# A change to a kernel

A Trainium2 kernel in raw Bass. Each change is traced through the code before it is run; then its result is given, and at the end why.

## The inputs

From the reference program:

~~~python
D_MODEL = 1024
BATCH = 1
SEQ = 1024
DEPTH = 2
DEC_BATCH = 8
DEC_SEQ = 8
PAST_LEN = 8192
PAGE_SIZE = 128
N_MIXERS = 2
N_ATT_LAYERS = (DEPTH + 1) // 2
N_DN_LAYERS = DEPTH // 2
EPS = 1e-6
N_HEADS = 8
HEAD_DIM = D_MODEL // N_HEADS
N_KV_HEADS = 2
GROUP = N_HEADS // N_KV_HEADS
ATT_WIDTH = N_HEADS * HEAD_DIM
IDX_HEADS = 8
IDX_DIM = 64
TOPK_MAX = 256
Q_BLOCK = 128
ATT_SIZES = (ATT_WIDTH, N_KV_HEADS * HEAD_DIM, N_KV_HEADS * HEAD_DIM, IDX_HEADS * IDX_DIM, IDX_DIM, IDX_HEADS, ATT_WIDTH)
ATT_IN = 2 * ATT_WIDTH + 2 * N_KV_HEADS * HEAD_DIM + IDX_HEADS * IDX_DIM + IDX_DIM + IDX_HEADS
DN_HEADS = 8
DN_DK = 128
DN_DV = 128
DN_WIDTH = DN_HEADS * DN_DV
CONV_W = 4
CONV_DIM = 2 * DN_HEADS * DN_DK + DN_WIDTH
CHUNK = 64
DN_IN = CONV_DIM + DN_WIDTH + 2 * DN_HEADS
kernel_name = 'dsa_gated_deltanet_hybrid_step'
_drawn_inputs = setup_inputs
def setup_inputs(seed: int = 0) -> dict:
    key = jax.random.key(seed)
    ks = jax.random.split(key, 24)
    n_pages = PAST_LEN // PAGE_SIZE
    n_pool = (5 * DEC_BATCH * n_pages) // 4
    def nrm(k, shape, scale=1.0):
        return scale * jax.random.normal(k, shape, jnp.float32)
    page_table = jax.random.permutation(ks[7], n_pool)[: DEC_BATCH * n_pages].reshape(DEC_BATCH, n_pages).astype(jnp.int32)
    dt = jnp.exp(jax.random.uniform(ks[20], (N_DN_LAYERS, DN_HEADS), jnp.float32, np.log(1e-3), np.log(1e-1)))
    return {
        'x_prompt': nrm(ks[0], (BATCH, SEQ, D_MODEL)),
        'x_sample': nrm(ks[1], (DEC_BATCH, DEC_SEQ, D_MODEL)),
        'cache_k': nrm(ks[2], (n_pool, PAGE_SIZE, N_ATT_LAYERS, N_KV_HEADS, HEAD_DIM)),
        'cache_v': nrm(ks[3], (n_pool, PAGE_SIZE, N_ATT_LAYERS, N_KV_HEADS, HEAD_DIM)),
        'cache_idx_k': nrm(ks[4], (n_pool, PAGE_SIZE, N_ATT_LAYERS, IDX_DIM)),
        'state_dn_S': nrm(ks[5], (DEC_BATCH, N_DN_LAYERS, DN_HEADS, DN_DK, DN_DV), 0.1),
        'state_dn_conv': nrm(ks[6], (DEC_BATCH, N_DN_LAYERS, CONV_W - 1, CONV_DIM)),
        'page_table': page_table,
        'att_norm': 1.0 + nrm(ks[8], (N_ATT_LAYERS, D_MODEL), 0.05),
        'att_w_in': nrm(ks[9], (N_ATT_LAYERS, D_MODEL, ATT_IN), D_MODEL ** -0.5),
        'att_q_gain': 1.0 + nrm(ks[10], (N_ATT_LAYERS, HEAD_DIM), 0.05),
        'att_k_gain': 1.0 + nrm(ks[11], (N_ATT_LAYERS, HEAD_DIM), 0.05),
        'att_ik_gain': 1.0 + nrm(ks[12], (N_ATT_LAYERS, IDX_DIM), 0.05),
        'att_w_out': nrm(ks[13], (N_ATT_LAYERS, ATT_WIDTH, D_MODEL), ATT_WIDTH ** -0.5),
        'dn_norm': 1.0 + nrm(ks[14], (N_DN_LAYERS, D_MODEL), 0.05),
        'dn_w_in': nrm(ks[15], (N_DN_LAYERS, D_MODEL, DN_IN), D_MODEL ** -0.5),
        'dn_conv_w': nrm(ks[16], (N_DN_LAYERS, CONV_W, CONV_DIM), CONV_W ** -0.5),
        'dn_A_log': jnp.log(jax.random.uniform(ks[17], (N_DN_LAYERS, DN_HEADS), jnp.float32, 1.0, 16.0)),
        'dn_dt_bias': dt + jnp.log(-jnp.expm1(-dt)),
        'dn_o_gain': 1.0 + nrm(ks[18], (N_DN_LAYERS, DN_DV), 0.05),
        'dn_w_out': nrm(ks[19], (N_DN_LAYERS, DN_WIDTH, D_MODEL), DN_WIDTH ** -0.5),
    }
def setup_inputs(seed=0):
    import zlib
    import numpy as np
    out = dict(_drawn_inputs(seed))
    spreads = {}
    factors = {'att_q_gain': 8.0}
    for name, (base, spread) in spreads.items():
        noise = np.random.default_rng([zlib.crc32(name.encode()), seed]).standard_normal(out[name].shape)
        drawn = base * np.exp(spread * noise) if base else spread * noise
        out[name] = __import__('jax').numpy.asarray(drawn.astype(out[name].dtype))
    for name, factor in factors.items():
        out[name] = (out[name] * factor).astype(out[name].dtype)
    return out
~~~

## The kernel

This version passes the check below. Parts that the changes do not touch are left out, as marked.

~~~python
from contextlib import ExitStack
import numpy as np
import concourse.bass as bass
from concourse import mybir
F32 = mybir.dt.float32
I32 = mybir.dt.int32
U32 = mybir.dt.uint32
ALU = mybir.AluOpType
ACT = mybir.ActivationFunctionType
AX = mybir.AxisListType
P = 128
DM = 1024
KT = DM // P
SEQ = 1024
NT = SEQ // P + 1
ROWS = NT * P
DB, DS = 8, 8
# ... lines 18 to 22 left out
H, G, HD = 8, 2, 128
# ... lines 24 to 27 left out
NB = SEQ // P
# ... lines 29 to 36 left out
GROUPS = ((2, 3), (4, 5, 6, 7))
SEARCH = [(group, k) for group in GROUPS for k in range(32 + len(group))]
# ... lines 39 to 45 stand in the diff
SEQ_ORDER = (0, 1, 4, 5, 2, 3, 6, 7)
NGI = PAST // (KEYS * P)
RING = 8
FRONT = {"tri": "c_tri", "blk": "c_blk", "m1c": "c_m1", "m2c": "c_m2", "lev": "c_lev", "bsel": "c_bsel", "i16": "c_i16", "b16": "c_b16"}
def cols(n):
    return slice(0, NS) if n == 0 else slice(NS + (n - 1) * P, NS + n * P)
def rows(n):
    return slice(0, NS if n == 0 else P)
# ... lines 54 to 63 left out
    def link(ins):
        n[0] += 1
        ins.then_inc(sem, 1)
        eng.wait_ge(sem, n[0])
# ... lines 68 to 73 left out
def prompt_topk(keep, junk, dve, link):
    def block(i):
        return keep["key_mask"][:, KM[i]:KM[i + 1]]
    cnt, rej, cand, room = (keep[k] for k in ("bs_cnt", "bs_rej", "bs_cand", "bs_room"))
# ... lines 78 to 89 left out
    def bit(group, k):
# ... lines 91 to 95 left out
        else:
# ... lines 97 to 99 left out
            nxt = 1 << (b - 1) if b else 0
# ... lines 101 to 122 left out
        self.keep, self.group, self.junk, self.sums, self.late, self.limit, self.nxt = keep, group, junk, sums, late, limit, nxt
# ... lines 124 to 165 left out
    d, keep = env["dram"], env["keep"]
# ... lines 167 to 170 left out
        def sb(name, shape, dt=F32):
            return ctx.enter_context(nc.sbuf_tensor(name, shape, dt))
        def sem(name):
            return new_sem(nc, env, "ix_" + name)
# ... lines 175 to 200 left out
        ident, xnT, ikT, iw_nat, key_mask = (keep[k] for k in ("ident", "xnT", "ikT", "iw_nat", "key_mask"))
# ... lines 202 to 206 left out
        xg_ok, ssx_ok, rsx_ok, tp_done, tp_evac = (sem(s) for s in ("xg_ok", "ssx_ok", "rsx_ok", "tp_done", "tp_evac"))
# ... lines 208 to 528 left out
    rows = d["cache_idx_k"].rearrange("n (j r) l e -> (n j) (r l e)", r=KEYS)
# ... lines 530 to 535 left out
    d, keep = env["dram"], env["keep"]
# ... lines 537 to 541 left out
        def sb(name, shape, dt=F32):
            return ctx.enter_context(nc.sbuf_tensor(name, shape, dt))
        def sem(name):
            return new_sem(nc, env, name)
# ... lines 546 to 673 left out
def head_project(nc, env, between):
    d, keep = env["dram"], env["keep"]
    m, NC, ACC = NT, 5, 6
    QK = (H + G) * HD
    with ExitStack() as ctx:
        def sb(name, shape, dt=F32):
            return ctx.enter_context(nc.sbuf_tensor(name, shape, dt))
        def sem(name):
            return new_sem(nc, env, "hp_" + name)
        wo = keep["wo"][:].rearrange("p h n -> p (h n)")
# ... lines 684 to 697 left out
        sums, late, limit, nxt = (sb(k, [P, 4]) for k in ("sign_sums", "too_high", "sign_limit", "next_float"))
        tpb = ctx.enter_context(nc.psum_tensor("tpb", [P, 2, 4, P], F32))
        acc = ctx.enter_context(nc.psum_tensor("acc", [P, ACC, 512], F32))
        ident, xnT, wa, kT, kTn, v_nat, rsx = (keep[k] for k in ("ident", "xnT", "w_kvq", "kT", "kT_new", "v_nat", "rsx"))
        wa_in, wb_in = env["wa_in"], [sem(f"wb_in{c}") for c in range(3)]
        const_in, gains_ok, pool_chain, qsc_ok = sem("const_in"), sem("gains_ok"), sem("pool_chain"), sem("qsc_ok")
        tp_done, tp_evac, mm_done, raw_ok, ssh_ok, rsh_ok, acc_rd, nat_ok = (
            sem(s) for s in ("tp_done", "tp_evac", "mm_done", "raw_ok", "ssh_ok", "rsh_ok", "acc_rd", "nat_ok"))
# ... lines 706 to 714 left out
        at = {q: k for k, q in enumerate(seq)}
# ... lines 716 to 797 left out
            def bank(n, c):
                k = at[n, c]
                if k >= ACC:
                    before = seq[k - ACC]
                    if before in raw_at:
                        pe.wait_ge(raw_ok, raw_at[before])
                    else:
                        pe.wait_ge(acc_rd, gate_at[before])
                return k
# ... lines 807 to 965 left out
        def _(dve):
            toplink = env["topk_chain"]["link"]
            topk, first = prompt_topk(keep, junk, dve, toplink), TOPK_IN["heads"][0]
# ... lines 969 to 1006 left out
def selection_homes(home):
    rows, at = {}, 4224
# ... lines 1009 to 1012 left out
        rows[name] = v if dt is F32 else v.bitcast(dt)
        at += width
    return rows
def extraction(env, sem):
    keep = env["keep"]
    scores, top_v, top_i = keep["scores"], keep["top_v"], keep["top_i"]
    state = {}
    def run(dve, first, last):
        link = state.setdefault("link", chain(dve, sem))
        for n in range(first, last):
# ... lines 1023 to 1026 left out
            elif n % 3 == 1:
# ... lines 1028 to 1031 left out
def prompt_attend(nc, env, between):
    d, keep = env["dram"], env["keep"]
# ... lines 1034 to 1040 stand in the diff
            return ctx.enter_context(nc.sbuf_tensor(name, shape, dt))
        def sem(name):
            return new_sem(nc, env, name)
        q, gate, x, og = (keep["first_blk"][k] for k in ("q", "gate", "x", "og"))
        lm = sb("lm", [P, LR, SEQ])
        nmx = sb("nmx_blk", [P, H])
# ... lines 1047 to 1053 stand in the diff
        nxt, ss, rss = keep["dn_ahead"], keep["dn_ss"], keep["dn_rs"]
        mhalf = sb("mhalf_pa", [P, 1])
        x1_in, ss_ok, rs_ok, xn_ok = [env["stores"]["dx_in0"], env["stores"]["dx_in1"]], *(env["stores"][k] for k in ("dss_ok", "drs_ok", "dxn_ok"))
        heads_out = [env["stores"][f"st{u}"] for u in range(2)]
        gx_in = sem("gx_in")
        half_ok = sem("half_pa")
        once = env["stores"]["pa_once"]
        q_in = [env["first_blk"][0], env["first_blk"][3]]
        g_in, xb_in = ([env["first_blk"][k], sem(t)] for k, t in ((1, "g_in1"), (2, "xb_in1")))
# ... lines 1063 to 1068 stand in the diff
        o_done = sem("ob_done")
        o_taken = sem("ob_taken")
        og_ok, og_last, ri_ok = sem("og_ok"), sem("og_last"), sem("ri_ok")
        pch = sem("pool_chain_pa")
        LAST_HALF = 2 * NB - 1
        y_out = [env["stores"][f"y1_out{u}"] for u in range(2)]
        dv = sem("dve_chain_pa")
        uses = [("l", 0), ("l", 1)]
        turns = []
        for s in range(NH + 1):
            i, h = divmod(s, H)
            if s + 2 < NH:
# ... lines 1081 to 1088 stand in the diff
        tp_at, n = {}, 0
        for t in turns:
            tp_at[t] = n
# ... lines 1092 to 1097 stand in the diff
        @block.sync
        def _(sp):
            def rows(i):
                return slice((i + 1) * P, (i + 2) * P)
            def load_q(i):
                sp.dma_start(q[:, i % 2, :, :].rearrange("p a b -> p (a b)"), d["qT_d"][rows(i), :]).then_inc(q_in[i % 2], 16)
            def load_gate(i):
                sp.dma_start(gate[:, i % 2, :], d["gate_d"][rows(i), :]).then_inc(g_in[i % 2], 16)
            def load_x(i):
                sp.dma_start(x[:, i % 2, :], d["x_all"][rows(i), :]).then_inc(xb_in[i % 2], 16)
            for rows_out, tile in env["last_heads"]:
                sp.dma_start(rows_out, tile).then_inc(heads_out[0], 16)
            sp.wait_ge(heads_out[0], 16 * (4 * (NT // 2) + 1))
            sp.wait_ge(heads_out[1], 16 * 4 * (NT // 2))
            load_gate(1)
# ... lines 1113 to 1142 stand in the diff
                v = og[:, i % 2, 512 * u:512 * (u + 1)]
                if u == 0:
                    pool.wait_ge(g_in[i % 2], 16 * (i // 2 + 1))
                pool.wait_ge(o_taken, 4 * k + 4)
# ... lines 1147 to 1150 left out
            def rms(t):
# ... lines 1152 to 1162 stand in the diff
                n = at[u]
                if n >= 2:
                    kind, k = uses[n - 2]
                    pe.wait_ge(lm_ok if kind == "l" else y_ok, k + 1)
                return ring[:, n % 2, :]
            def logits(hc):
# ... lines 1169 to 1171 left out
                dst = claim(("l", hc))
# ... lines 1173 to 1176 left out
            def turn(t, src, count):
                for n in range(0, count, 4):
                    b = tp_at[t] + n // 4
                    if b >= 2:
                        pe.wait_ge(tp_evac, b - 1)
# ... lines 1182 to 1187 left out
            def weigh(hc):
                g = hc % H // GRP
# ... lines 1190 to 1195 stand in the diff
                ins.then_inc(o_done, 1)
            def turn_out(i):
                pe.wait_ge(og_ok, min(2 * (i + 1), LAST_HALF))
# ... lines 1199 to 1213 stand in the diff
                i, h = divmod(hc, H)
                if hc + 2 < NH:
# ... lines 1216 to 1229 stand in the diff
                h, w = hc % H, tiles(hc) * P
# ... lines 1231 to 1233 left out
            def evac(t, count, dst):
                for n in range(0, count, 4):
                    b, m = tp_at[t] + n // 4, min(4, count - n)
                    act.wait_ge(tp_done, b + 1)
                    out, src = dst[:, n:n + m, :].rearrange("p a b -> p (a b)"), tpb[:, b % 2, 0:m, :].rearrange("p a b -> p (a b)")
# ... lines 1239 to 1247 stand in the diff
                if i >= 2 and h == 0:
                    act.wait_ge(tp_done, turned(("og", i - 2)))
                act.copy(og[:, i % 2, h * HD:(h + 1) * HD], ops[:, hc % 2, 0:HD]).then_inc(o_taken, 1)
            exps(0)
            for hc in range(NH):
                i, h = divmod(hc, H)
                if i >= 1 and h == OG_AT:
                    out_turned(i - 1)
                if hc + 1 < NH:
                    exps(hc + 1)
                if i == SQUARE_AT and h in (6, 7):
                    t = h - 6
                    act.wait_ge(x1_in[t], 16)
                    if t == 1:
                        act.wait_ge(ss_ok, 1)
# ... lines 1263 to 1271 stand in the diff
            link = chain(dve, dv)
# ... lines 1273 to 1279 stand in the diff
                    dve.wait_ge(exp_ok, hc - H + 1)
                dve.tensor_tensor_reduce(lm[:, hc % LR, 0:w], ring[:, at["l", hc] % 2, 0:w], key_mask[:, KM[i]:KM[i] + w],
# ... lines 1282 to 1288 left out
            def normed(hc):
                i, h = divmod(hc, H)
                if hc == 4 * LAST_HALF:
                    dve.wait_ge(og_ok, LAST_HALF - 1)
                    dve.wait_ge(g_in[i % 2], 16 * (i // 2 + 1))
                dve.wait_ge(exp_ok, hc + 1)
                link(dve.reciprocal(ri[:, h:h + 1], rs[:, h:h + 1]))
# ... lines 1296 to 1316 stand in the diff
                    normed(hc - 2)
                elif hc >= 2 and (hc - 2) % 4 == 3:
                    inverse((hc - 2) // 4)
                if i == NORM_AT and h in (6, 7):
                    t = h - 6
# ... lines 1322 to 1332 stand in the diff
        for n, (key, reader) in enumerate(uses):
            seen[id(reader)] = seen.get(id(reader), 0) + 1
            self.at[key], self.turn[key] = n, seen[id(reader)]
    def slot(self, key):
        return self.at[key] % self.size
    def claim(self, pe, key):
        n = self.at[key]
        if n >= self.size:
            before, reader = self.uses[n - self.size]
            pe.wait_ge(reader, self.turn[before])
        return n % self.size
    def filled(self, key):
        return self.at[key] + 1
KR, EARLY_KEYS = 8, 4
# ... lines 1347 to 1349 left out
def gather_keys_of(pool, env, j):
    keep = env["keep"]
    rows = keep["scores"][:, 0:512 * KR].rearrange("p (r c e) -> p r c e", c=2, e=256)
# ... lines 1353 to 1357 left out
def dn_inputs(nc, env, between):
    d, keep = env["dram"], env["keep"]
# ... lines 1360 to 1362 left out
    with ExitStack() as ctx:
        def sb(name, shape, dt=F32):
            return ctx.enter_context(nc.sbuf_tensor(name, shape, dt))
        def sem(name):
            return new_sem(nc, env, name)
        wz_rest = keep["home"][:, 0:KT * 528].rearrange("p (k n) -> p k n", k=KT)
        baT = sb("ba_turned", [P, 2 * P])
        ahead = keep["dn_ahead"]
# ... lines 1371 to 1379 left out
        acc = ctx.enter_context(nc.psum_tensor("acc_dn", [P, 6, 512], F32))
        ba, al, dtb, w_ch, cw_n = (keep[k] for k in ("ba", "a_log", "dt_bias", "w_ch", "conv_w_nat"))
        junk = w_ch[:, WR, :, :].rearrange("p k n -> p (k n)")
        once = sem("dn_once")
        wz_in = [env["stores"]["wz_in0"], sem("wz_in1"), sem("wz_in2")]
        x_in = [env["stores"]["dx_in0"], env["stores"]["dx_in1"], sem("dx_in2")]
        y_out = [env["stores"][f"y1_out{u}"] for u in range(2)]
        ss_ok, rs_ok, xn_ok = (env["stores"][k] for k in ("dss_ok", "drs_ok", "dxn_ok"))
        tp_done, tp_evac = sem("dtp_done"), sem("dtp_evac")
# ... lines 1389 to 1392 left out
        prod, sa_ok, sb_ok, t_ok, p1_ok, p5_ok, u1_ok, u2_ok, c22_ok, c12_ok, c21_ok = (
            sem("dz_" + k) for k in ("prod", "sa_ok", "sb_ok", "t_ok", "p1_ok", "p5_ok", "u1_ok", "u2_ok", "c22_ok", "c12_ok", "c21_ok"))
        st = [env["stores"][f"z_out{u}"] for u in range(2)]
        PAIRS, PRODUCTS = NB // 2, 7
        half1, half2 = slice(0, 4), slice(4, 8)
        w0, w1 = keep["w_z0"][:], wz_rest[:, :, 0:512]
        b11, b12, b21, b22 = w0[:, half1, :], w1[:, half1, :], w0[:, half2, :], w1[:, half2, :]
        T1, T2, T3, T4 = (keep["w_kvq"][:].rearrange("p k n -> p (k n)")[:, 2048 * k:2048 * (k + 1)].rearrange("p (k n) -> p k n", k=4) for k in range(4))
        room = keep["w_out_s"][:].rearrange("p h n -> p (h n)")
        S1, S2, S3, S4 = (room[:, 512 * k:512 * (k + 1)].rearrange("p (k n) -> p k n", k=4) for k in range(4))
        p1, p5, u1, u2 = (room[:, 2048 + 512 * k:2048 + 512 * (k + 1)] for k in range(4))
        def made(p, r):
            return PRODUCTS * (p - 1) + r + 1
        def gated(n):
            return 2 * n + 2 if n < 2 else 4 * (n // 2) + 3 + n % 2
        def bank(p, k):
            return acc[:, 3 * ((p - 1) % 2) + k, :]
# ... lines 1410 to 1416 left out
        def _(sp):
            def rows(n):
                return slice((n + 1) * P, (n + 2) * P)
            def load(n):
                sp.wait_ge(y_out[n % 2], 16 * (n // 2 + 1))
                sp.dma_start(x[n % XR], d["y1_d"][rows(n), :]).then_inc(x_in[n % XR], 16)
            def load_w(c):
# ... lines 1424 to 1430 stand in the diff
            sp.dma_start(go[:], d["dn_o_gain"][0:1, :].partition_broadcast(P)).then_inc(once, 16)
            sp.dma_start(al[:], d["dn_A_log"][0:1, :].partition_broadcast(P)).then_inc(once, 16)
            sp.dma_start(dtb[:], d["dn_dt_bias"][0:1, :].partition_broadcast(P)).then_inc(once, 16)
# ... lines 1434 to 1436 left out
            def store(n):
                sp.wait_ge(gz_ok, n + 1)
                sp.dma_start(d["z_d"][rows(n), :], gz[:, n % 2, :]).then_inc(st[n % 2], 16)
# ... lines 1440 to 1487 left out
        def _(pe):
# ... lines 1489 to 1502 left out
            def product(dst, left, right, first, last):
                for k in range(4):
                    ins = pe.matmul(dst, left[:, k, :], right[:, k, :], start=(first and k == 0), stop=(last and k == 3), skip_group_check=True)
                ins.then_inc(prod, 1)
# ... lines 1507 to 1565 left out
            def evac(n):
                for u in range(2):
                    act.wait_ge(tp_done, 2 * n + u + 1)
                    act.copy(xT[:, 4 * u:4 * u + 4, n * P:(n + 1) * P], tpb[:, u, :, :]).then_inc(tp_evac, 1)
# ... lines 1570 to 1621 left out
        def _(dve):
# ... lines 1623 to 1648 left out
            def sums_a(p):
# ... lines 1650 to 1654 left out
                link(dve.tensor_tensor(S1, tokens(n + 1, half1), tokens(n + 1, half2), ALU.add))
                dve.tensor_tensor(S2, S1, tokens(n, half1), ALU.subtract).then_inc(sa_ok, 1)
            def sums_b(p):
                n = 2 * p
                if p >= 2:
                    dve.wait_ge(prod, made(p - 1, 5))
                dve.wait_ge(sa_ok, p)
                dve.tensor_tensor(S3, tokens(n, half1), tokens(n + 1, half1), ALU.subtract)
                dve.tensor_tensor(S4, tokens(n, half2), S2, ALU.subtract).then_inc(sb_ok, 1)
# ... lines 1664 to 1670 stand in the diff
                dve.tensor_tensor(T4, T2, b21, ALU.subtract).then_inc(t_ok, 1)
                dve.wait_ge(t_ok, 1)
            def part1(p):
                dve.wait_ge(p1_ok, p)
                if p >= 2:
                    dve.wait_ge(c12_ok, p - 1)
                dve.tensor_tensor(u1, p1, bank(p, 1), ALU.add).then_inc(u1_ok, 1)
            def part2(p):
# ... lines 1679 to 1687 left out
            def out12(p):
                dve.wait_ge(prod, made(p, 5))
                dve.wait_ge(u1_ok, p)
                dve.tensor_tensor(th[:, 0, 512:1024], u1, bank(p, 2), ALU.add).then_inc(c12_ok, 1)
            def out21(p):
                dve.wait_ge(prod, made(p, 6))
                dve.tensor_tensor(th[:, 1, 0:512], u2, bank(p, 0), ALU.subtract).then_inc(c21_ok, 1)
# ... lines 1695 to 1745 left out
        ins = dve.tensor_scalar(found[:, g, :], sel["pg2"], float(n), sel["ptf"][:, n:n + 1], ALU.is_equal, ALU.mult)
# ... lines 1747 to 1753 left out
def conv_attend(nc, env, between):
    d, keep = env["dram"], env["keep"]
    ident, xT, kTn, cw, og = (keep[k] for k in ("ident", "xT", "kT_new", "conv_w", "og_s"))
# ... lines 1757 to 1759 left out
    NCH = CONV // P
# ... lines 1761 to 1769 left out
    PAIRS = NCH // 2
    PRODUCTS = 7
# ... lines 1772 to 1784 left out
    def made(i, r):
        return PRODUCTS * (i - 1) + r + 1
    with ExitStack() as ctx:
        def sb(name, shape, dt=F32):
            return ctx.enter_context(nc.sbuf_tensor(name, shape, dt))
        def sem(name):
            return new_sem(nc, env, name)
# ... lines 1792 to 1795 left out
        sums = sb("weight_sums", [P, 4, 4, P])
# ... lines 1797 to 1823 left out
        wo = [keep["w_out_s"][:], keep["scores"][:, 0:H * 512].rearrange("p (h n) -> p h n", h=H)]
# ... lines 1825 to 1835 left out
        acc2 = ctx.enter_context(nc.psum_tensor("acc_ch2", [P, 512], F32))
        bank = (acc[:, 0, :], acc[:, 1, :], acc2[:])
# ... lines 1838 to 1843 left out
        half1, half2 = slice(0, 4), slice(4, 8)
        b11, b21, b22 = xT[:, half1, 0:512], xT[:, half2, 0:512], xT[:, half2, 512:1024]
        t1x, t2x, t3x = keep["w_out_s"][:, half1, :], keep["w_out_s"][:, half2, :], xT[:, half1, 512:1024]
        S1, S2, S3, S4 = (sums[:, k, :, :] for k in range(4))
        w_in, cw_in = env["w_ch_in"] + [sem("w_ch3_in")], env["cw_in"]
        prod, p1_ok, p5_ok, c11_ok, s12_ok, s34_ok, t_ok, u1_ok, u2_ok, c22_ok, c12_ok, c21_ok = (
            sem("st_" + s) for s in ("prod", "p1_ok", "p5_ok", "c11_ok", "s12_ok", "s34_ok", "t_ok", "u1_ok", "u2_ok", "c22_ok", "c12_ok", "c21_ok"))
# ... lines 1851 to 2028 left out
            def product(i, r, dst, left, right, first, last):
                for k in range(4):
                    ins = pe.matmul(dst, left[:, k, :], right[:, k, :], start=(first and k == 0), stop=(last and k == 3), skip_group_check=True)
                ins.then_inc(prod, 1)
                beside(pair_point(i, r))
# ... lines 2034 to 2109 left out
            def out11(i):
                act.wait_ge(prod, made(i, 3))
                act.wait_ge(conv_ok, 2 * i - 1)
                act.copy(xp[:, 0, 3:3 + 512], bank[0]).then_inc(c11_ok, 1)
# ... lines 2114 to 2220 left out
            def part1(i):
                dve.wait_ge(p1_ok, i)
                if i >= 2:
                    dve.wait_ge(c12_ok, i - 1)
                dve.tensor_tensor(u1[:], p1[:], bank[1], ALU.add).then_inc(u1_ok, 1)
            def part2(i):
                dve.wait_ge(prod, made(i, 4))
                if i >= 2:
                    dve.wait_ge(c21_ok, i - 1)
                dve.tensor_tensor(u2[:], p1[:], bank[1], ALU.add).then_inc(u2_ok, 1)
            def out22(i):
                dve.wait_ge(p5_ok, i)
                dve.wait_ge(u2_ok, i)
                dve.wait_ge(tail_ok, 2 * i)
                dve.wait_ge(conv_ok, 2 * i)
                dve.tensor_tensor(xp[:, 1, 3 + 512:], u2[:], p5[:], ALU.add).then_inc(c22_ok, 1)
            def out12(i):
                dve.wait_ge(prod, made(i, 5))
                dve.wait_ge(u1_ok, i)
                dve.wait_ge(tail_ok, 2 * i - 1)
                dve.wait_ge(conv_ok, 2 * i - 1)
                dve.tensor_tensor(xp[:, 0, 3 + 512:], u1[:], bank[2], ALU.add).then_inc(c12_ok, 1)
            def out21(i):
                dve.wait_ge(prod, made(i, 6))
                dve.tensor_tensor(xp[:, 1, 3:3 + 512], u2[:], bank[0], ALU.subtract).then_inc(c21_ok, 1)
# ... lines 2246 to 2297 left out
            def gated(t):
                dve.wait_ge(ot_done, t + 1)
                for g in range(G):
                    hh = slice(g * GRP, (g + 1) * GRP)
                    ins = dve.tensor_tensor(og[:, hh, t * QT:(t + 1) * QT], lgt[:, g * HD:(g + 1) * HD].rearrange("p (q h) -> p h q", h=H)[:, hh, :],
                                            gT[g][:, :, t * QT:(t + 1) * QT], ALU.mult)
                ins.then_inc(o_ok, 1)
# ... lines 2305 to 2371 left out
def dn_sample(nc, env):
    d, keep = env["dram"], env["keep"]
    ident, cw = keep["ident"], keep["conv_w"]
    NCH = CONV // P
# ... lines 2376 to 2380 left out
    with ExitStack() as ctx:
        def sb(name, shape, dt=F32):
            return ctx.enter_context(nc.sbuf_tensor(name, shape, dt))
        def sem(name):
            return new_sem(nc, env, "sm_" + name)
# ... lines 2386 to 2414 left out
        acc = ctx.enter_context(nc.psum_tensor("acc_s", [P, 2, 512], F32))
        cbp = ctx.enter_context(nc.psum_tensor("cb_ps", [P, 2, 512], F32))
        beta, g = keep["beta"], keep["g"]
        once = sem("once")
# ... lines 2419 to 2603 left out
            def gated(n):
                cs = slice(n * CG, (n + 1) * CG)
                dve.wait_ge(tanh_ok, n + 1)
                dve.scalar_tensor_tensor(y[:, cs, :], thc[:, cs, :], 1.0, y[:, cs, :], ALU.add, ALU.mult).then_inc(silu_ok, 1)
# ... lines 2608 to 2639 left out
def dn_scan(nc, env):
    d, keep = env["dram"], env["keep"]
# ... lines 2642 to 2644 left out
    with ExitStack() as ctx:
        def sb(name, shape, dt=F32):
            return ctx.enter_context(nc.sbuf_tensor(name, shape, dt))
        def sem(name):
            return new_sem(nc, env, "sc_" + name)
        wo = keep["home"][:].rearrange("p (h n) -> p h n", h=H)
# ... lines 2651 to 2665 left out
        LN = H * NB
# ... lines 2667 to 2669 left out
        prod = sb("blk_prod", [LN, 512])
# ... lines 2671 to 2691 left out
        ogT = sb("ogT_dn", [P, H, P])
# ... lines 2693 to 2701 left out
        PA = ctx.enter_context(nc.psum_tensor("PA", [P, 4, 512], F32))
        PB = ctx.enter_context(nc.psum_tensor("PB", [P, 3, 512], F32))
        PY = ctx.enter_context(nc.psum_tensor("PY", [P, 512], F32))
# ... lines 2705 to 2725 left out
        PAIRS = DB // 2
# ... lines 2727 to 3122 left out
            def turned(n):
                for r in range(2):
                    rb.claim(pe, ("oT", n, r))
                    pe.wait_ge(og_ok if r else half_ok, n + 1)
                    for h in range(HG):
                        ins = pe.transpose(b4(("oT", n, r))[:, h, :], o[:, HG * r + h, :], ident[:])
                    ins.then_inc(fb, 1)
# ... lines 3130 to 3345 left out
            def turned(n):
                for r in range(2):
                    if n == NT - 1:
                        act.wait_ge(fa, ra.filled(("oT", n, r)))
                        act.copy(ogT[:, hs(r), :], a4(("oT", n, r))).then_inc(a_act, 1)
                        continue
                    act.wait_ge(fb, rb.filled(("oT", n, r)))
                    act.copy(ogT[:, hs(r), :], b4(("oT", n, r))).then_inc(b_act, 1)
# ... lines 3354 to 3568 left out
            def sums(n):
                for r in range(2):
                    dve.wait_ge(fb, rb.filled(("oi", n, r)))
                    if n == 0:
                        dve.wait_ge(qs_ok, r + 1)
                    else:
                        dve.wait_ge(b_act, rb.turn["qS", n, r])
                    dve.tensor_tensor(o[:, hs(r), :], b4(("oi", n, r)), qs[:, hs(r), :], ALU.add).then_inc(b_dve, 1)
# ... lines 3577 to 3683 left out
    q, hh = p // 8, p % 8
# ... lines 3685 to 3700 left out
def build(nc, d):
    with ExitStack() as ctx:
        def sb(name, shape, dt=F32, c=ctx):
            return c.enter_context(nc.sbuf_tensor(name, shape, dt))
        keep = {"ident": sb("ident", [P, P]), "beta": sb("beta", [P, NT, H]), "g": sb("g", [P, NT, H])}
        stores = {k: ctx.enter_context(nc.semaphore(k)) for k in (
            "st0", "st1", "ik_out0", "ik_out1", "ik_out2", "iwl_out", "pa_once", "wz_in0", "dx_in0", "dx_in1", "dss_ok", "drs_ok", "dxn_ok", "wo_s_in0", "wo_s_in1", "xs_in", "dg_in", "ws_in0", "ws_in1", "ws_in2", "ys_done", "front_in", "q1_in", "gy1_in", "ss_in", "nbs_out", "extract", "y1_out0", "y1_out1", "z_out0", "z_out1",
            "qkv_out0", "qkv_out1", "qkv_out2", "qkv_out3", "qkv_out4", "qkv_out5", "nb_out", "y2_out0", "y2_out1", "s_out")}
        env = {"dram": d, "keep": keep, "stores": stores, "sems": []}
# ... lines 3710 to 3712 left out
            keep[name] = late.enter_context(nc.sbuf_tensor(name, shape, dt, side="right"))
# ... lines 3714 to 3738 left out
            keep["wo"] = sb("w_out_att", [P, H, DM], F32, att)
# ... lines 3740 to 3742 left out
                keep[name] = ahead_rows.enter_context(nc.sbuf_tensor(name, shape, F32, side="right"))
# ... lines 3744 to 3753 left out
        ring = keep["S_s"][:].rearrange("p a b -> p (a b)")
# ... lines 3755 to 3784 left out
    ins = {k: v for k, v in a.items() if k not in ("x_sample", "x_prompt")}
# ... lines 3786 to 3810 left out
~~~

## The check

Each version is built for the chip and then run in the instruction-level simulator with its race detector on. The run must end, and the outputs must be finite and agree with the reference within bounds. A version can fail by a data race, a semaphore race, a deadlock, NaN or inf, wrong values, a read of memory that it has not written, or a refusal by the build. The simulator fills memory that was never written with NaN and refuses most reads of bytes that still belong to an earlier tile.

## Change 1, to the kernel above

~~~diff
--- before.py
+++ after.py
@@ -39,7 +39,7 @@
 TOPK_IN = {"index": (0, 3), "index_late": (3, 6), "sample_scores": (6, 40), "heads": (34 + 32, len(SEARCH))}
 SIGN_FROM = 40 - 34
 NX = 3 * TOPK // 8
-NX_P, NX_B = 55, 93
+NX_P, NX_L, NX_B = 55, 91, 93
 NX_C = 0
 WR = 3
 KEYS, RPG = 16, 8
@@ -1034,7 +1034,10 @@
     ident, kT, v_nat, key_mask, wo = (keep[k] for k in ("ident", "kT", "v_nat", "key_mask", "wo"))
     NH = NB * H
     LR = 3
-    OG_AT, Y_AT, RES_AT = 3, 4, 5
+    OG_AT, Y_AT = 3, 6
+    PAIRS = NB // 2
+    ORDER = ("11", "S2", "S1", "12", "S3", "S4", "22")
+    LAST_ORDER = ("11", "12", "S2", "S1", "S3", "S4", "22")
     SQUARE_AT, NORM_AT = 3, 6
     with ExitStack() as ctx:
         def sb(name, shape, dt=F32):
@@ -1047,7 +1050,14 @@
         rs = sb("rs_blk", [P, H])
         ri = sb("ri_blk", [P, H])
         pT = sb("pT_blk", [P, 2, NB, P])
-        ogT = sb("ogT_blk", [P, H, P])
+        room = keep["xnT"][:].rearrange("p k n -> p (k n)")
+        ogT = [sb("ogT_blk", [P, H, P])[:], room[:, 7680:8704].rearrange("p (h q) -> p h q", h=H)]
+        T1, T2, T4 = (room[:, 2048 * k:2048 * (k + 1)].rearrange("p (h n) -> p h n", h=4) for k in range(3))
+        S1, S2 = (room[:, 6144 + 512 * k:6144 + 512 * (k + 1)].rearrange("p (h q) -> p h q", h=4) for k in range(2))
+        uv = room[:, 7168:7680]
+        half1, half2 = slice(0, 4), slice(4, 8)
+        b11, b12, b21, b22 = (wo[:, hh, 512 * c:512 * (c + 1)] for hh in (half1, half2) for c in range(2))
+        a11, a12, a21, a22 = (ogT[t][:, hh, :] for t in range(2) for hh in (half1, half2))
         ring = ctx.enter_context(nc.psum_tensor("ring", [P, 2, SEQ], F32))
         tpb = ctx.enter_context(nc.psum_tensor("tp_blk", [P, 2, 4, P], F32))
         ops = ctx.enter_context(nc.psum_tensor("o_blk", [P, 2, 512], F32))
@@ -1063,6 +1073,8 @@
         ring_done = sem("ring_done")
         lm_ok = sem("lm_ok")
         y_ok = sem("y_ok")
+        prod, t_ok, s_ok, s4_ok, s_last, s4_last, p1_ok, u1_ok, u2_ok, c11_ok, c12_ok, c22_ok, px12, pxu2 = (
+            sem("yp_" + t) for t in ("prod", "t_ok", "s_ok", "s4_ok", "s_last", "s4_last", "p1_ok", "u1_ok", "u2_ok", "c11_ok", "c12_ok", "c22_ok", "px12", "pxu2"))
         exp_ok = sem("p_ok")
         tp_done = sem("tpb_done")
         tp_evac = sem("tpb_evac")
@@ -1081,8 +1093,8 @@
                 uses.append(("l", s + 2))
             if (h == OG_AT and 1 <= i) or s == NH:
                 turns.append(("og", i - 1 if s < NH else NB - 1))
-            if (h == Y_AT and 1 <= i) or s == NH:
-                uses.append(("y", i - 1 if s < NH else NB - 1))
+            if (h == Y_AT and i in (2, 4, 6)) or s == NH:
+                uses.append(("y", i // 2 - 1))
             if s < NH:
                 turns.append(("p", s))
         at = {u: n for n, u in enumerate(uses)}
@@ -1092,6 +1104,14 @@
             n += 2 if t[0] == "og" else (t[1] // H + 4) // 4
         def tiles(hc):
             return hc // H + 1
+        def made(p, name):
+            return 7 * p + (ORDER if p < PAIRS - 1 else LAST_ORDER).index(name) + 1
+        def bank(p, k):
+            return ring[:, at["y", p] % 2, 512 * k:512 * (k + 1)] if k < 2 else ops[:, 0, :]
+        def blocks_before(hc):
+            return sum(H * i + Y_AT <= hc for i in (2, 4, 6))
+        def part(t, c):
+            return x[:, t % 2, 512 * c:512 * (c + 1)]
         def turned(t):
             return tp_at[t] + (2 if t[0] == "og" else (tiles(t[1]) + 3) // 4)
         block = ctx.enter_context(nc.Block())
@@ -1113,30 +1133,51 @@
             load_x(1)
             for i in range(NB):
                 if i + 2 < NB:
-                    sp.wait_ge(ring_done, at["l", i * H + H - 1] + 1)
+                    sp.wait_ge(ring_done, i * H + H)
                     load_q(i + 2)
                     sp.wait_ge(og_ok, 2 * (i + 1))
                     load_gate(i + 2)
-                if i == NB - 1:
-                    env["last_rows"] = x[:, i % 2, :]
-                    continue
-                sp.wait_ge(y_ok, i + 1)
-                sp.dma_start(d["y1_d"][(i + 1) * P:(i + 2) * P, :], x[:, i % 2, :]).then_inc(y_out[i % 2], 16)
-                if i + 2 < NB:
-                    sp.wait_ge(y_out[i % 2], 16 * (i // 2 + 1))
-                    load_x(i + 2)
-                if i == 0:
-                    sp.wait_ge(heads_out[0], 16 * (4 * (NT // 2 + 1) + 1))
-                if i < 2:
-                    sp.dma_start(nxt[:, i, :], d["y1_d"][rows(i), :]).then_inc(x1_in[i], 16)
+                if i % 2 == 1 and i < NB - 1:
+                    sp.wait_ge(y_ok, i // 2 + 1)
+                    for t in (i - 1, i):
+                        sp.dma_start(d["y1_d"][rows(t), :], x[:, t % 2, :]).then_inc(y_out[t % 2], 16)
+                    if i == 1:
+                        sp.wait_ge(heads_out[0], 16 * (4 * (NT // 2 + 1) + 1))
+                    for t in (i - 1, i):
+                        sp.wait_ge(y_out[t % 2], 16 * (t // 2 + 1))
+                        load_x(t + 2)
+                        if t < 2:
+                            sp.dma_start(nxt[:, t, :], d["y1_d"][rows(t), :]).then_inc(x1_in[t], 16)
                 if i == NORM_AT - 2:
                     sp.wait_ge(ss_ok, 2)
                     sp.dma_start(nxt[:, 2, :], d["dn_norm"][0:1, :].partition_broadcast(P)).then_inc(gx_in, 16)
                     sp.dma_start(keep["w_z0"][:], d["dn_w_in"].rearrange("l (k p) n -> p (l k) n", p=P)[:, :, CONV:CONV + 512]).then_inc(env["stores"]["wz_in0"], 16)
+            env["last_rows"] = x
         @block.gpsimd
         def _(pool):
             link = chain(pool, pch)
             link(pool.memset(mhalf[:], -0.5))
+            def sums(p):
+                pool.wait_ge(tp_evac, turned(("og", 2 * p + 1)))
+                if p >= 1:
+                    pool.wait_ge(prod, 7 * p)
+                link(pool.tensor_tensor(S1, a21, a22, ALU.add))
+                pool.tensor_tensor(S2, S1, a11, ALU.subtract)
+                pool.tensor_tensor(a21, a11, a21, ALU.subtract).then_inc(s_ok, 1)
+            def rows_out(p):
+                a, b = 2 * p, 2 * p + 1
+                for t in (a, b):
+                    pool.wait_ge(xb_in[t % 2], 16 * (p + 1))
+                pool.wait_ge(u1_ok, p + 1)
+                pool.tensor_tensor(part(a, 1), part(a, 1), uv, ALU.add).then_inc(px12, 1)
+                if p < PAIRS - 1:
+                    pool.wait_ge(s_ok, p + 1)
+                    pool.wait_ge(prod, made(p, "S2"))
+                    pool.tensor_tensor(S2, a12, S2, ALU.subtract).then_inc(s4_ok, 1)
+                pool.wait_ge(u2_ok, p + 1)
+                pool.wait_ge(c22_ok, p + 1)
+                pool.tensor_tensor(part(b, 1), part(b, 1), uv, ALU.add)
+                pool.tensor_tensor(part(b, 0), part(b, 0), uv, ALU.add).then_inc(pxu2, 1)
             def gated(k):
                 i, u = divmod(k, 2)
                 hh = slice(4 * u, 4 * u + 4)
@@ -1152,11 +1193,27 @@
                 pool.wait_ge(ss_ok, t + 1)
                 link(pool.tensor_scalar(ss[:, t, :], ss[:, t, :], 1.0 / DM, EPS, ALU.mult, ALU.add))
                 pool.tensor_tensor(rss[:, t, :], ss[:, t, :], mhalf[:], ALU.pow).then_inc(rs_ok, 1)
-            for k in range(LAST_HALF):
+            pool.wait_ge(once, 32)
+            link(pool.tensor_tensor(T1, b12, b11, ALU.subtract))
+            gated(0)
+            gated(1)
+            pool.tensor_tensor(T2, b22, T1, ALU.subtract).then_inc(t_ok, 1)
+            gated(2)
+            gated(3)
+            sums(0)
+            pool.tensor_tensor(b12, b22, b12, ALU.subtract).then_inc(t_ok, 1)
+            pool.wait_ge(t_ok, 2)
+            pool.tensor_tensor(T4, T2, b21, ALU.subtract).then_inc(t_ok, 1)
+            for k in range(4, LAST_HALF):
                 gated(k)
+                if k % 4 == 0:
+                    rows_out(k // 4 - 1)
+                if k % 4 == 3:
+                    sums(k // 4)
                 if k == 2 * SQUARE_AT + 2:
                     rms(0)
                     rms(1)
+            rows_out(PAIRS - 1)
         @block.tensor
         def _(pe):
             def claim(u):
@@ -1190,6 +1247,8 @@
                 pe.wait_ge(tp_evac, turned(("p", hc)))
                 if hc >= 2:
                     pe.wait_ge(o_taken, hc - 1)
+                if hc % 2 == 0 and blocks_before(hc):
+                    pe.wait_ge(c12_ok, blocks_before(hc))
                 for k in range(tiles(hc)):
                     ins = pe.matmul(ops[:, hc % 2, 0:HD], pT[:, hc % 2, k, :], v_nat[:, k + 1, g * HD:(g + 1) * HD],
                                     start=(k == 0), stop=(k == tiles(hc) - 1))
@@ -1199,15 +1258,37 @@
                 if i == NB - 1:
                     pe.wait_ge(og_last, 4)
                 turn(("og", i), og[:, i % 2, :], H)
-            def out_proj(i):
-                dst = claim(("y", i))
-                pe.wait_ge(tp_evac, turned(("og", i)))
-                if i == 0:
-                    pe.wait_ge(once, 32)
-                for a in range(0, DM, 512):
-                    for h in range(H):
-                        ins = pe.matmul(dst[:, a:a + 512], ogT[:, h, :], wo[:, h, a:a + 512], start=(h == 0), stop=(h == H - 1))
-                ins.then_inc(ring_done, 1)
+            def product(p, name):
+                last = p == PAIRS - 1
+                if name == "11":
+                    claim(("y", p))
+                    pe.wait_ge(tp_evac, turned(("og", 2 * p if last else 2 * p + 1)))
+                    dst, left, right, first, end = bank(p, 0), a11, b11, True, False
+                elif name == "S2":
+                    pe.wait_ge(s_last if last else s_ok, 1 if last else p + 1)
+                    pe.wait_ge(t_ok, 1)
+                    dst, left, right, first, end = bank(p, 1), S2, T2, True, True
+                elif name == "S1":
+                    pe.wait_ge(o_taken, NH if last else H * (2 * p + 2) + Y_AT - 1)
+                    dst, left, right, first, end = bank(p, 2), S1, T1, True, False
+                elif name == "12":
+                    pe.wait_ge(p1_ok, p + 1)
+                    dst, left, right, first, end = bank(p, 0), a12, b21, False, True
+                elif name == "S3":
+                    pe.wait_ge(u1_ok, p + 1)
+                    pe.wait_ge(t_ok, 2)
+                    dst, left, right, first, end = bank(p, 1), a21, b12, True, True
+                elif name == "S4":
+                    pe.wait_ge(c22_ok, p + 1)
+                    pe.wait_ge(s4_last if last else s4_ok, 1 if last else p + 1)
+                    dst, left, right, first, end = bank(p, 2), S2, b22, False, True
+                else:
+                    pe.wait_ge(c11_ok, p + 1)
+                    pe.wait_ge(t_ok, 3)
+                    dst, left, right, first, end = bank(p, 0), a22, T4, True, True
+                for k in range(4):
+                    ins = pe.matmul(dst, left[:, k, :], right[:, k, :], start=(first and k == 0), stop=(end and k == 3), skip_group_check=True)
+                ins.then_inc(prod, 1)
             logits(0)
             logits(1)
             for hc in range(NH):
@@ -1216,14 +1297,17 @@
                     logits(hc + 2)
                 if i >= 1 and h == OG_AT:
                     turn_out(i - 1)
-                if i >= 1 and h == Y_AT:
-                    out_proj(i - 1)
+                if i in (2, 4, 6) and h == Y_AT:
+                    for name in ORDER:
+                        product(i // 2 - 1, name)
                 turn_probs(hc)
                 if hc >= 1:
                     weigh(hc - 1)
             weigh(NH - 1)
+            product(PAIRS - 1, "11")
             turn_out(NB - 1)
-            out_proj(NB - 1)
+            for name in LAST_ORDER[1:]:
+                product(PAIRS - 1, name)
         @block.scalar
         def _(act):
             def exps(hc):
@@ -1239,9 +1323,14 @@
                     ins = act.copy(out, src)
                     ins.then_inc(tp_evac, 1)
             def out_turned(i):
-                if i >= 1:
-                    act.wait_ge(ring_done, at["y", i - 1] + 1)
-                evac(("og", i), H, ogT)
+                if i >= 2:
+                    act.wait_ge(prod, 7 * (i // 2))
+                evac(("og", i), H, ogT[i % 2])
+            def first_product(p):
+                act.wait_ge(prod, made(p, "11"))
+                if p >= 1:
+                    act.wait_ge(pxu2, p)
+                act.copy(uv, bank(p, 0)).then_inc(p1_ok, 1)
             def take_out(hc):
                 i, h = divmod(hc, H)
                 act.wait_ge(o_done, hc + 1)
@@ -1263,9 +1352,12 @@
                     act.activation(nxt[:, 2, :], nxt[:, t, :], ACT.Square, accum_out=ss[:, t, :]).then_inc(ss_ok, 1)
                 if hc >= 2:
                     take_out(hc - 2)
+                if i in (2, 4, 6) and h == Y_AT:
+                    first_product(i // 2 - 1)
                 evac(("p", hc), tiles(hc), pT[:, hc % 2, :, :])
             take_out(NH - 2)
             take_out(NH - 1)
+            first_product(PAIRS - 1)
             out_turned(NB - 1)
         @block.vector
         def _(dve):
@@ -1273,7 +1365,7 @@
             def masked(hc):
                 i, h = divmod(hc, H)
                 w = tiles(hc) * P
-                dve.wait_ge(ring_done, at["l", hc] + 1)
+                dve.wait_ge(ring_done, hc + 1)
                 if hc >= LR:
                     dve.wait_ge(tp_done, turned(("p", hc - LR)))
                 if hc >= H:
@@ -1296,21 +1388,52 @@
                 dve.wait_ge(o_taken, hc + 1)
                 dve.scalar_tensor_tensor(og[:, i % 2, h * HD:(h + 1) * HD], og[:, i % 2, h * HD:(h + 1) * HD], ri[:, h:h + 1],
                                          gate[:, i % 2, h * HD:(h + 1) * HD], ALU.mult, ALU.mult).then_inc(og_last, 1)
-            def residual(i):
-                xv = x[:, i % 2, :]
-                dve.wait_ge(xb_in[i % 2], 16 * (i // 2 + 1))
-                dve.wait_ge(ring_done, at["y", i] + 1)
-                dve.tensor_tensor(xv, xv, ring[:, at["y", i] % 2, :], ALU.add).then_inc(y_ok, 1)
+            def last_sums():
+                dve.wait_ge(tp_evac, turned(("og", NB - 1)))
+                dve.wait_ge(prod, 7 * (PAIRS - 1))
+                link(dve.tensor_tensor(S1, a21, a22, ALU.add))
+                dve.tensor_tensor(S2, S1, a11, ALU.subtract)
+                dve.tensor_tensor(a21, a11, a21, ALU.subtract).then_inc(s_last, 1)
+            def last_sum4():
+                dve.wait_ge(s_last, 1)
+                dve.wait_ge(prod, made(PAIRS - 1, "S2"))
+                dve.tensor_tensor(S2, a12, S2, ALU.subtract).then_inc(s4_last, 1)
+            def part1(p):
+                dve.wait_ge(p1_ok, p + 1)
+                dve.wait_ge(prod, made(p, "S2"))
+                dve.tensor_tensor(uv, uv, bank(p, 1), ALU.add).then_inc(u1_ok, 1)
+            def out22(p):
+                dve.wait_ge(xb_in[1], 16 * (p + 1))
+                dve.wait_ge(prod, made(p, "S1"))
+                v = part(2 * p + 1, 1)
+                dve.tensor_tensor(v, v, bank(p, 2), ALU.add).then_inc(c22_ok, 1)
+            def out11(p):
+                dve.wait_ge(xb_in[0], 16 * (p + 1))
+                dve.wait_ge(prod, made(p, "12"))
+                v = part(2 * p, 0)
+                dve.tensor_tensor(v, v, bank(p, 0), ALU.add).then_inc(c11_ok, 1)
+            def part2(p):
+                dve.wait_ge(prod, made(p, "S3"))
+                dve.wait_ge(px12, p + 1)
+                dve.tensor_tensor(uv, uv, bank(p, 1), ALU.add).then_inc(u2_ok, 1)
+            def out12(p):
+                dve.wait_ge(prod, made(p, "S4"))
+                dve.wait_ge(px12, p + 1)
+                v = part(2 * p, 1)
+                dve.tensor_tensor(v, v, bank(p, 2), ALU.add).then_inc(c12_ok, 1)
+            def out21(p):
+                dve.wait_ge(prod, made(p, "22"))
+                dve.wait_ge(pxu2, p + 1)
+                v = part(2 * p + 1, 0)
+                dve.tensor_tensor(v, v, bank(p, 0), ALU.subtract).then_inc(y_ok, 1)
             def span(hc):
                 i, h = divmod(hc, H)
-                return (0.5 * i + 0.28 if i >= 3 and hc < NH - 3 else 0.0) + (13.9 if i >= 1 and h == Y_AT else 0.0)
+                return (0.5 * i + 0.28 if i >= 3 and hc < NH - 3 else 0.0) + (18.0 if i in (2, 4, 6) and h == Y_AT else 0.0)
             total, ahead = sum(span(hc) for hc in range(NH)), 0.0
             masked(0)
             masked(1)
             for hc in range(NH):
                 i, h = divmod(hc, H)
-                if i >= 1 and h == RES_AT:
-                    residual(i - 1)
                 if hc + 2 < NH:
                     masked(hc + 2)
                 if hc - 2 >= 4 * LAST_HALF:
@@ -1322,11 +1445,35 @@
                     dve.wait_ge(rs_ok, t + 1)
                     dve.wait_ge(gx_in, 16)
                     dve.scalar_tensor_tensor(nxt[:, t, :], nxt[:, t, :], rss[:, t, :], nxt[:, 2, :], ALU.mult, ALU.mult).then_inc(xn_ok, 1)
-                between(dve, NX_P + int((NX_B - NX_P) * ahead / total + 0.5), NX_P + int((NX_B - NX_P) * (ahead + span(hc)) / total + 0.5))
+                first, end = (NX_P + int((NX_L - NX_P) * v / total + 0.5) for v in (ahead, ahead + span(hc)))
                 ahead += span(hc)
+                if i in (2, 4, 6) and h == Y_AT:
+                    p = i // 2 - 1
+                    a, b, c = (min(first + k, end) for k in (1, 2, 3))
+                    between(dve, first, a)
+                    part1(p)
+                    between(dve, a, b)
+                    out22(p)
+                    out11(p)
+                    between(dve, b, c)
+                    part2(p)
+                    out12(p)
+                    out21(p)
+                    first = c
+                between(dve, first, end)
+            p = PAIRS - 1
             normed(NH - 2)
             normed(NH - 1)
-            residual(NB - 1)
+            last_sums()
+            out11(p)
+            between(dve, NX_L, NX_L + 1)
+            part1(p)
+            last_sum4()
+            out22(p)
+            between(dve, NX_L + 1, NX_L + 2)
+            part2(p)
+            out12(p)
+            out21(p)
 class Ring:
     def __init__(self, size, uses):
         self.size, self.uses, self.at, self.turn, seen = size, uses, {}, {}, {}
@@ -1424,7 +1571,8 @@
                 a, w = CH[c]
                 sp.dma_start(wz_rest[:, :, a - CONV - 512:a - CONV - 512 + w],
                              d["dn_w_in"].rearrange("l (k p) n -> p (l k) n", p=P)[:, :, a:a + w]).then_inc(wz_in[c], 16)
-            sp.dma_start(d["y1_d"][NB * P:(NB + 1) * P, :], env["last_rows"]).then_inc(y_out[(NB - 1) % 2], 16)
+            for n in (NB - 2, NB - 1):
+                sp.dma_start(d["y1_d"][rows(n), :], env["last_rows"][:, n % 2, :]).then_inc(y_out[n % 2], 16)
             load(2)
             load_w(1)
             load_w(2)
@@ -1664,7 +1812,8 @@
             def inputs():
                 dve.wait_ge(wz_in[0], 16)
                 dve.wait_ge(wz_in[1], 16)
-                dve.wait_ge(y_out[(NB - 1) % 2], 16 * (NB // 2))
+                for t in range(2):
+                    dve.wait_ge(y_out[t], 16 * (NB // 2))
                 link(dve.tensor_tensor(T1, b12, b11, ALU.subtract))
                 link(dve.tensor_tensor(T2, b22, T1, ALU.subtract))
                 dve.tensor_tensor(T3, b22, b12, ALU.subtract)
~~~

### Trace

**Step 1. The hunks, in order.**
- Constants: `NX_L = 91` joins `NX_P`, `NX_B`.
- Setup: `RES_AT` goes and `Y_AT` is 6. `PAIRS` = 4, two product orders.
- Buffers: `ogT` becomes two tiles, the second in `keep["xnT"]` with T1, T2, T4, S1, S2 and `uv`.
- Fourteen `yp_` semaphores.
- `uses` holds one "y" entry per pair; `made`, `bank`, `blocks_before` and `part` are new.
- SP: stores and reloads of `x` in pairs; `last_rows` is all of `x`.
- Pool: `sums`, `rows_out`, T sums, b12 overwritten.
- PE: seven products per pair, into a ring slot and `ops[:, 0, :]`.
- ACT: `first_product`, new gate in `out_turned`.
- DVE: recombination, last sums, new `between` splits.
- `dn_inputs`: two late stores and two waits.

**Step 2. Algebra.** P1 = a11·b11 is copied to `uv`, and "12" adds a12·b21 in bank 0, giving c11. `part1` makes uv = P1 + S2·T2. Pool adds that to `part(a, 1)`. Bank 2 holds S1·T1, which `out22` adds to `part(b, 1)`; "S4" then accumulates (a12 − S2)·b22, and `out12` adds the total. `part2` adds S3·T3 to `uv`; Pool adds it to both halves of row b; `out21` subtracts a22·T4. With T3 = b22 − b12 and T4 = T2 − b21 this is the Winograd form, every sign right. The generators yield a11, a12, a21, a22 and b11, b12, b21, b22 in that order.

**Step 3. Room in xnT.** The cuts are 0–6144 (T1, T2, T4), 6144–7168 (S1, S2), 7168–7680 (`uv`), 7680–8704 (ogT[1]). They are disjoint. `cols` ends at NS + 1024, with NS = 64, so 8·1088 = 8704 fits exactly. The allocation line and any later holder of these bytes are left out. A printed reader of xnT in the attention stage is `head_project`, the stage before. Each sub-buffer is written before it is read: T by Pool, `uv` by `act.copy`, ogT by `evac`.

**Step 4. T sums on Pool.** Does T1 read `wo` too soon? `pool.wait_ge(once, 32)` precedes it. PE lost its own wait, but "11" follows `turn_out`, which waits `og_ok`, raised by Pool after that wait. T2 reads T1 after `link`. b12 is overwritten after T1's linked read. `t_ok` rises 1, 2, 3 from one queue, and T4 waits for 2. S3 waits 2 and "22" waits 3, which matches.

**Step 5. Semaphore counts of ring_done.** Products now raise `prod`, so `ring_done` counts logits only. `masked` uses hc + 1 and SP uses i·H + H. No printed line still adds "y" uses. The increment in `logits` is left out.

**Step 6. Ring slots, pair 0.** At s = 22 the list gains l24 (index 24), then y0 (25), then l25 (26), l26 (27). y0 takes slot 1 after l23, waiting `lm_ok` 24. l26 reclaims slot 1 on `y_ok` 1, which `out21` raises last. By then the ACT copy is finished, since "12" waited `p1_ok`, and all other readers of the slot are earlier DVE instructions. y3 has index 67, after l62 at 65: `lm_ok` 63. Correct.

**Step 7. PSUM bank conflicts within a slot.** "12" writes bank 0 after `p1_ok`. "S3" rewrites bank 1 after `u1_ok`. "22" rewrites bank 0 after `c11_ok`. "S4" adds in bank 2 after `c22_ok`. Nothing uses `start` in bank 0 between "11" and "12", so the written bits survive, as the Trainium skill's PSUM page requires for accumulation.

**Step 8. Bank 2 against `weigh`.** "S1" at hc = 22 waits `o_taken` 8·2 + 5 = 21, covering hc = 20, the last even head weighed. ACT does `take_out(20)` in turn 22 before `first_product`. `weigh(22)` runs in turn 23 and waits `c12_ok` ≥ `blocks_before(22)` = 1. Pair 1: 37, taken at 38; pair 2: 53, taken at 54. The last waits NH = 64. `weigh(21)` uses the other bank.

**Step 9. Deadlock at hc = 22?**
- PE issues `logits(24)` first, so DVE `masked(24)` can finish. It needs `tp_done` of p21, issued the turn before.
- ACT does `exps(23)`, `take_out(20)`, then waits `prod` 1. "11" needs `tp_evac` of og 1, evacuated at hc = 19.
- Pool runs gated(3) (`o_taken` 16), sums(0), gated(4) (`o_taken` 20, its inverse at DVE turn 21), then `rows_out(0)` on `u1_ok`. DVE's `part2` waits `px12`, which Pool reaches.
- "S4" needs `s4_ok`: Pool issues it after `px12`, needing only `prod` S2.

No cycle is found. Pair 1 repeats it with gated(8), whose gate tile 4 SP loads in its trip 2, before it waits `y_ok` 2.

**Step 10. SP order.** Trip 1 loads q 3 and gate 3 before waiting `y_ok` 1, so PE reaches hc = 22. q 4 follows in trip 2, needed at hc = 30. `x1_in` is raised in trip 1; ACT wants it at hc = 30. Trip 4 waits `ss_ok` 2, met at hc = 31. `rms` now runs after `rows_out(1)`, needed at hc = 54. Each reload of `x` waits its own store's `y_out`.

**Step 11. ogT reuse.** `out_turned(2)` and (3) wait `prod` 7, (4) and (5) wait 14, (6) and (7) wait 21. `prod` 7·k implies S4 ran, hence Pool's reads of a12 and S2 finished. a21 is overwritten in place after the linked S1 read. `sums(1)` waits `prod` 7 before rewriting S1 and S2.

**Step 12. uv and x between engines.** DVE rewrites `uv` in `part2` after `px12`; its own `part1` write is ordered through `u1_ok` and Pool. The DRAIN warning on the Vector engine page about same-engine reads is thereby met. ACT rewrites `uv` after `pxu2` p. Row b's right half goes DVE then Pool (`c22_ok`), its left half Pool then DVE (`pxu2`). `y_ok` thus covers all four halves.

**Step 13. Last pair.** PE order: "11", turn_out(7), "12", S2, S1, S3, S4, "22"; `made` picks LAST_ORDER. ACT: take_outs, first_product (prod 22, pxu2 3), out_turned(7). DVE: normed raises `og_last` to 4, `last_sums` waits that evacuation, `out11` waits 23, `part1` 24, `last_sum4`, `out22` 25. Pool skips S4 and finishes on `u2_ok`, `c22_ok`. All waits are reachable.

**Step 14. between.** The loop ends at NX_L = 91; two calls reach 93 = NX_B. `min(first + k, end)` keeps the splits monotone, with no item lost.

**Step 15. dn_inputs.** Rows 6 and 7 are stored late, raising both `y_out` to 64. `inputs()` waits 16·4 for both before T1–T4 overwrite `w_kvq`. Where `first_blk` lies is left out; the wait on both slots covers the added store. `rows` is defined in that SP body.

**Step 16. Operands.** Pool touches SBUF only; each DVE sum has at most one PSUM input; each product writes one 512-column bank. Semaphore total: `new_sem` is left out, so the fourteen more cannot be counted.

**Step 17. Weighing.** No fault was found in the printed lines. The riskiest new access is S1·T1 in `ops[:, 0, :]`, shared with head outputs; `pe.wait_ge(o_taken, ...)` and the `c12_ok` wait in `weigh` close it. Residual doubt lies in xnT's holder and the semaphore total. The forecast is a pass.

Verdict before the run: it passes the check (chance of passing: 84 in 100).

### Result

The version passed the check. It also gave the right result on a Trainium2 chip.

## Why change 1 passed

A near version deadlocked:

~~~text
DeadlockException: Deadlock detected!
simulate(): machine quiescent with 19 timeline(s) still parked — deadlock:
  core 0 I-4232: parked on SemWait { wait: SyncWait { sync_type: semaphore, id: 226, ant_name: Some("y_ok"), wait_mode: sem_ge_imm, wait_value: Some(2), wait_reg: None }, receive_overhead_ns: 0 }
  core 0 I-4342: parked on SemWait { wait: SyncWait { sync_type: semaphore, id: 234, ant_name: Some("yp_u1_ok"), wait_mode: sem_ge_imm, wait_value: Some(2), wait_reg: None }, receive_overhead_ns: 35 }
[cut]
~~~

From that version to this one:

~~~diff
--- before.py
+++ after.py
@@ -1134,5 +1134,5 @@
             for i in range(NB):
                 if i + 2 < NB:
-                    sp.wait_ge(ring_done, at["l", i * H + H - 1] + 1)
+                    sp.wait_ge(ring_done, i * H + H)
                     load_q(i + 2)
                     sp.wait_ge(og_ok, 2 * (i + 1))
@@ -1366,5 +1366,5 @@
                 i, h = divmod(hc, H)
                 w = tiles(hc) * P
-                dve.wait_ge(ring_done, at["l", hc] + 1)
+                dve.wait_ge(ring_done, hc + 1)
                 if hc >= LR:
                     dve.wait_ge(tp_done, turned(("p", hc - LR)))
~~~

The easiest place to break was the count on `ring_done`. The change keeps places for "y" uses in `uses`, now one per pair, but raises `prod`, not `ring_done`, for the products. So `ring_done` counts logits only, and `dve.wait_ge(ring_done, hc + 1)` keeps the wait right.

The near version waits on `at["l", hc] + 1`, an index that still includes "y" uses. At hc = 38 DVE reaches `masked(40)`: l40 has index 41, after one "y", so the wait asks for 42. Only l0 to l40, 41 increments, have been issued. l41 comes in PE's next trip, behind pair 1's seven products, of which "S3" needs `u1_ok` 2. That comes from `part1(1)`, which DVE issues after `masked(40)`.

The message fits: `yp_u1_ok` at 2 is likely PE's "S3" or Pool's `rows_out(1)`, and `y_ok` at 2 likely SP's trip 3. In pair 0 `masked(24)` asked for 25, which l24 supplied, so the first pair got through. SP's near count asked only one logit too many at i = 3 and, with the likely reading of `y_ok`, was passed. The rule, a wait must count only what raises its semaphore, comes from the code; the message shows the deadlock.

The trace in hindsight. The forecast was right. Step 5 decided it: "`ring_done` counts logits only" and "`masked` uses hc + 1 and SP uses i·H + H" give the count and the two waits by which this version differs from the deadlocked one. Step 9's claim for pair 1 rests on that count.

Recounted: y0 at 25, y3 at 67, `o_taken` 21, 37 and 53, `prod` 22 to 25, `y_out` 64.

Step 17 named the shared `ops` bank as the riskiest access, while the near run broke on the count.

Steps 3, 5, 15 and 16 leaned on left-out lines: the holder of xnT, the increment in `logits`, the home of `first_blk`, the semaphore total. The passing simulator run settles these for the checker; the chip's right result is separate evidence.

To carry over. When a change moves some users of a shared ring onto another semaphore, recount every wait that derives its value from the ring index, and test it at the second such user as well as the first, since the index carries no offset yet at the first, and an offset of one may still get through until the second.
